# A change to a kernel

A Trainium2 kernel in raw Bass. Each change is traced through the code before it is run; then its result is given, and at the end why.

## The inputs

From the reference program:

~~~python
D_MODEL = 1024
BATCH = 1
SEQ = 256
DEPTH = 2
DEC_BATCH = 8
DEC_SEQ = 4
PAST_LEN = 256
PAGE_SIZE = 128
N_HEADS = 8
HEAD_DIM = D_MODEL // N_HEADS
IDX_HEADS = 8
IDX_DIM = 64
IDX_TOPK = 256
IDX_QBLOCK = 64
ATTN_SCALE = HEAD_DIM ** -0.5
ATTN_SPLITS = (N_HEADS * HEAD_DIM,
               2 * N_HEADS * HEAD_DIM,
               3 * N_HEADS * HEAD_DIM,
               3 * N_HEADS * HEAD_DIM + IDX_HEADS * IDX_DIM,
               3 * N_HEADS * HEAD_DIM + IDX_HEADS * IDX_DIM + IDX_DIM)
ATTN_IN = 3 * N_HEADS * HEAD_DIM + IDX_HEADS * IDX_DIM + IDX_DIM + IDX_HEADS
GM_CHUNK = 128
GM_WIDTH = D_MODEL
GM_GROUPS = 8
GM_GROUP_DIM = GM_WIDTH // GM_GROUPS
D_FF = 2816
N_EXPERTS = 8
TOP_K_EXPERTS = 2
D_FF_EXPERT = 3584
N_ATTN_LAYERS = (DEPTH + 1) // 2
N_GMLP_LAYERS = DEPTH // 2
EPS = 1e-6
NEG = -1e30
kernel_name = 'dsa_gmlp_hybrid_step'
~~~

The reference program's inputs, by name, type and shape:

~~~text
x_prompt: float32 [1, 256, 1024]
x_sample: float32 [8, 4, 1024]
cache_k: float32 [1, 20, 128, 8, 128]
cache_v: float32 [1, 20, 128, 8, 128]
cache_kidx: float32 [1, 20, 128, 64]
page_table: int32 [8, 2]
norm_mix: float32 [2, 1024]
norm_ffn: float32 [2, 1024]
attn_w_in: float32 [1, 1024, 3656]
attn_g_q: float32 [1, 128]
attn_g_k: float32 [1, 128]
attn_g_kidx: float32 [1, 64]
attn_w_out: float32 [1, 1024, 1024]
gm_w_in: float32 [1, 1024, 2048]
gm_ln_g: float32 [1, 1024]
gm_ln_b: float32 [1, 1024]
gm_w_s: float32 [1, 8, 128, 128]
gm_b_s: float32 [1, 8, 128]
gm_w_out: float32 [1, 1024, 1024]
ffn_w_gate: float32 [1, 1024, 2816]
ffn_w_up: float32 [1, 1024, 2816]
ffn_w_down: float32 [1, 2816, 1024]
moe_w_router: float32 [1, 1024, 8]
moe_w_gate: float32 [1, 8, 1024, 3584]
moe_w_up: float32 [1, 8, 1024, 3584]
moe_w_down: float32 [1, 8, 3584, 1024]
~~~

## The kernel

This version passes the check below. Parts that the changes do not touch are left out, as marked.

~~~python
import itertools
from contextlib import ExitStack
import concourse.bass as bass
from concourse import mybir
from concourse.alu_op_type import AluOpType as ALU
F32 = mybir.dt.float32
F32R = mybir.dt.float32r
I32 = mybir.dt.int32
ACT = mybir.ActivationFunctionType
AX = mybir.AxisListType
P = 128
D = 1024
KD = D // P
NP = 256
NSEQ, TS = 8, 4
NS = NSEQ * TS
T = NP + NS
ROWS = [P, P, NS]
H, HD = 8, 128
IH, ID = 8, 64
PAST = 256
PAGES = PAST // P
WS = PAST + TS
TOPK_P, TOPK_S = 64, 65
DFF, DFE = 2816, 3584
NFB = DFF // P
E = 8
CH = 512
NCH = DFE // CH
# ... lines 30 to 36 left out
MAXBLK = (T + P - 1) // P
ITEMS = E * MAXBLK
FAR = 1000.0
V_AT = 11
QU = 4
WRING = 4
NV = 5
WD = 3
GATE, UP, DOWN = range(3)
HALF = SLOT // 2
BODY = []
for _c in range(1, NCH + 1):
    BODY += [(GATE, _c), (UP, _c), (DOWN, _c - 1)]
LAST = BODY[:-3] + BODY[-1:]
PRO = [(GATE, 0), (UP, 0)]
PER_ITEM = len(BODY)
HI = 2 * PER_ITEM
HPRO = 2 * len(PRO)
# ... lines 55 to 58 left out
        self.banks, self.full_sem, self.freed_sem = banks, full, freed
        self.order, self.index = [], {}
    def add(self, name, consumer):
        self.index[name] = len(self.order)
        self.order.append(consumer)
    def ap(self, name):
        return self.banks[self.index[name] % len(self.banks)]
    def full(self, name):
        return self.full_sem, self.index[name] + 1
    def freed(self, name):
        n = self.index[name]
        who = self.order[n]
        return self.freed_sem[who], self.order[:n + 1].count(who)
    def free_sem(self, name):
        return self.freed_sem[self.order[self.index[name]]]
    def room(self, engine, name):
        n = self.index[name] - len(self.banks)
        if n >= 0:
            who = self.order[n]
            engine.wait_ge(self.freed_sem[who], self.order[:n + 1].count(who))
def build(nc, a, out):
    ctx = ExitStack()
    def sem(name):
        return ctx.enter_context(nc.semaphore(name))
    def sb(name, shape, dt=F32, stack=None):
        return (stack or ctx).enter_context(nc.sbuf_tensor(name, shape, dt))
    def both(name, shape, stack=None):
        with ExitStack() as under:
            bits12 = sb(name + "_r", shape, F32R, stack=under)
        return sb(name, shape, stack=stack), bits12
# ... lines 89 to 91 left out
    qix = sb("qix", [P, NSEQ, IH, TS], stack=idx)
    kisq = sb("kisq", [P, T], stack=idx)
    rls = sb("rls", [P, 2, WS], stack=idx)
# ... lines 95 to 105 left out
    iota = sb("iota", [P, P])
# ... lines 107 to 113 left out
    gT = sb("gT", [P, 35], stack=trunk)
    rt = sb("rt", [P, T], stack=trunk)
    rk = sb("rk", [P, 4], stack=trunk)
    early = ExitStack()
    hE, hE_r = both("hE", [P, KD, T], early)
# ... lines 119 to 132 left out
    kiT = sb("kiT", [P, T], stack=early)
# ... lines 134 to 173 left out
    kipT = sb("kipT", [P, NSEQ * PAGES, P], stack=early)
# ... lines 175 to 201 left out
    moe = ExitStack()
# ... lines 203 to 206 left out
    slot_of = sb("slot_of", [P, 3, ITEMS + 1], stack=moe)
    comb = sb("comb", [P, 3, ITEMS + 1], stack=moe)
    cnt_i = sb("cnt_i", [1, 1], I32, stack=moe)
    pick = sb("pick", [P, 3, P], F32R, stack=moe)
    pickT = sb("pickT", [P, 3 * P], F32R, stack=moe)
# ... lines 212 to 220 left out
    ysb, ysbh = both("ysbh", [P, D], moe)
    xgr, ysbl = both("ysbl", [P, D], moe)
    heTh = sb("heTh", [P, CH], F32R, stack=moe)
# ... lines 224 to 228 left out
    ex = sb("ex", [P, 3, E], stack=route)
    cden = sb("cden", [P, 3, 4], stack=route)
    pos = sb("pos", [P, 3, E], stack=route)
    cnt = sb("cnt", [P, 8], stack=route)
    route.close()
    heTl = sb("heTl", [P, CH], F32R, stack=moe)
    he = sb("he", [P, CH], stack=moe)
    xtok = sb("xtok", [P, 3, D], stack=moe)
# ... lines 237 to 239 left out
    wr = sb("wr", [P, KD, E], stack=router_only)
    wrg = sb("wrg", [P, KD, NS], stack=router_only)
# ... lines 242 to 248 stand in the diff
    mine = sb("mine", [P, 3, 2, 2, E], stack=moe)
    first = sb("first", [P, 3, E], stack=moe)
    row_at = sb("row_at", [P, 3, 2], I32, stack=moe)
    slots_from = sb("slots_from", [P, 2], I32, stack=moe)
    slots_to = sb("slots_to", [P, 2], I32, stack=moe)
    ss = sb("ss", [P, 2, 4], stack=moe)
    rtok = sb("rtok", [P, 4], stack=moe)
    moe.close()
    slot_rows = nc.dram_tensor("slot_rows", [ITEMS * P, 2], I32).ap()
    x_rows = nc.dram_tensor("x_rows", [T + P, D], F32).ap()
    z_rows = nc.dram_tensor("z_rows", [T + P, D], F32).ap()
    banks = [ctx.enter_context(nc.psum_tensor(f"bank{i}", [P, 512], F32)) for i in range(8)]
    a_full, a_act, a_dve = sem("a_full"), sem("a_act"), sem("a_dve")
    b_full, b_act, b_dve = sem("b_full"), sem("b_act"), sem("b_dve")
    A = Bank(banks[0:6], a_full, {"act": a_act, "dve": a_dve})
    B = Bank(banks[6:8], b_full, {"act": b_act, "dve": b_dve})
# ... lines 265 to 270 left out
    par_ok, kisq_ok, kiroot, kiT_ok, kip2_ok, kieps_ok = (sem(n) for n in ("par_ok", "kisq_ok", "kiroot", "kiT_ok", "kip2_ok", "kieps_ok"))
    hg_ready = sem("hg_ready")
    score_ok, masked, smask_ok, selw_ok = (sem(n) for n in ("score_ok", "masked", "smask_ok", "selw_ok"))
    qsq, qroot, qk_ok = (sem(n) for n in ("qsq", "qroot", "qk_ok"))
    neg_ok, exp_ok, p_ok = (sem(n) for n in ("neg_ok", "exp_ok", "p_ok"))
    kt_free, part_used = sem("kt_free"), sem("part_used")
    v_head, v_tail, v_used, o_used = (sem(n) for n in ("v_head", "v_tail", "v_used", "o_used"))
    pair_ok, stat_zero, stat_head = (sem(n) for n in ("pair_ok", "stat_zero", "stat_head"))
    qz_ok = sem("qz_ok")
    stored, kv_stored = sem("stored"), sem("kv_stored")
    ln_ok, lnroot, ws_ok, wsS_ok = (sem(n) for n in ("ln_ok", "lnroot", "ws_ok", "wsS_ok"))
    mk_ok, mix_ok, ln_bad = (sem(n) for n in ("mk_ok", "mix_ok", "ln_bad"))
    moe_zero, neg_m1, ex_ok, sel_ok, items_ok = (sem(n) for n in ("moe_zero", "neg_m1", "ex_ok", "sel_ok", "items_ok"))
    d_head, d_tail, p_tail, d_used = (sem(n) for n in ("d_head", "d_tail", "p_tail", "d_used"))
    h_head, h_tail, hh_head, hh_tail = (sem(n) for n in ("h_head", "h_tail", "hh_head", "hh_tail"))
    q_head, q_tail, q_used = sem("q_head"), sem("q_tail"), sem("q_used")
# ... lines 287 to 292 stand in the diff
        ("ss_zero", "ss_ok", "ssum_ok", "rroot", "uT_ok", "wrg_ok"))
    t_full, pg_full, ga_full, sc_full = (sem(n) for n in ("t_full", "pg_full", "ga_full", "sc_full"))
# ... lines 295 to 300 stand in the diff
        ("sg_ok", "he_ok", "heT_ok", "xg_ok", "pickT_ok", "y_ok", "pick_ok", "sc_ok"))
    SCORES = {3 + g: g for g in range(6)}
# ... lines 303 to 307 left out
        A.add(("xt", c), "dve")
    B.add(("ssq", 0), "act")
# ... lines 310 to 316 stand in the diff
    A.add("wrep", "dve")
    for n in range(16):
# ... lines 319 to 331 stand in the diff
            A.add(("vs", 1), "dve")
    B.add(("qkn", 15), "act")
    for half in range(2):
# ... lines 335 to 337 left out
        for half in range(2):
# ... lines 339 to 374 left out
    for half in range(2):
# ... lines 376 to 394 left out
    for half in range(2):
# ... lines 396 to 404 left out
    w_gi, w_go = a["gm_w_in"][0], a["gm_w_out"][0]
    Q0, K0, V0, QI0 = 0, H * HD, 2 * H * HD, 3 * H * HD
# ... lines 407 to 413 stand in the diff
    stream += [(("kp", i), A.full(("ktr", 4 * i + 3, 1))) for i in range(4)]
    stream += [(("vp", i), A.full(("ov", i, 1))) for i in range(4)]
    stream += [(("wo", i), A.full(("wo", 4 * i + 3))) for i in range(2)]
    for i in range(6):
        last = min(4 * i + 3, NFB - 1)
        stream += [(("fg", i), A.full(("fg", last))), (("fu", i), A.full(("fu", last)))]
    for half in range(2):
        for part in range(3):
# ... lines 422 to 436 left out
    for half in range(2):
# ... lines 438 to 441 left out
    for half in range(2):
        for part in range(3):
            quarters += [(("fd", half, part), "rows", q) for q in range(min(8, NFB - 8 * part) // 2)]
    for half in range(2):
# ... lines 446 to 468 left out
    def of_pair(g, pg, e, part, bank=None):
# ... lines 470 to 476 left out
    def arrival(i, g):
        s = expert_slot(g)
        return w_in[s], i * (16 * PER_ITEM // RING) + 16 * (base_count[s] + g // RING + 1)
    def hi_buf(n):
        return wqh[:, n % NH, :] if n else first_hi[:]
    def lo_buf(n):
        return wql[:, n % NH, :]
# ... lines 484 to 487 left out
    def half_of(g, h, ring=ring):
        return ring[expert_slot(g)][:, HALF * h:HALF * h + HALF]
# ... lines 490 to 506 left out
    o_y = out["y_prompt"][0], out["y_sample"].rearrange("b t d -> (b t) d")
# ... lines 508 to 515 left out
    def rows_of(pair, m):
        return pair[0][P * m:P * m + P, :] if m < 2 else pair[1]
    heTh2, heTl2 = (t[:, 0:4, :].rearrange("p k s -> p (k s)") for t in (xgh, xgl))
    block = ctx.enter_context(nc.Block())
    @block.sync
    def _(sp):
# ... lines 522 to 590 left out
        for g, (kind, c) in enumerate(PRO + BODY):
            if g < RING:
                sp.wait_ge(*stream[N0 + g - RING][1])
            else:
                sp.wait_ge(q_tail, U0 + 2 * (g - RING + 1))
            expert_tile(c // NCH, g, kind, c % NCH)
        sp.wait_ge(items_ok, 1)
        last_item = sp.value_load(cnt_i[0:1, 0:1], min_val=E - 1, max_val=ITEMS - 1)
        def expert_body(i, tiles):
            for t, (kind, c) in enumerate(tiles):
                g = len(PRO) + t
                sp.wait_ge(q_tail, i * HI + (U0 + 2 * (g - RING + 1)))
                expert_tile((i + c // NCH) % E, g, kind, c % NCH)
# ... lines 604 to 609 stand in the diff
        def link(ins):
            done[0] += 1
            ins.then_inc(pchain, 1)
            pool.wait_ge(pchain, done[0])
# ... lines 614 to 617 left out
        def select(t, op, fill, base, pattern, cm):
            return nc.gpsimd.affine_select(out=t, in_=t, compare_op=op, fill=fill, base=base, pattern=pattern,
                                           channel_multiplier=cm)
# ... lines 621 to 663 left out
        for part in range(2):
# ... lines 665 to 678 left out
        pool.wait_ge(*A.freed(("go", KD - 1)))
# ... lines 680 to 683 left out
        last = nc.gpsimd.memset(htok[2 * NS:P, 4, :].bitcast(F32), 0.0)
# ... lines 685 to 687 left out
        link(nc.gpsimd.tensor_scalar(ex[:], sel[:], 1.0, -NEG, ALU.subtract, ALU.mult))
        link(nc.gpsimd.tensor_tensor(ex[:], ex[:], lg[:, :, 0:E], ALU.add))
        pool.wait_ge(rroot, 2)
        link(nc.gpsimd.tensor_tensor(cden[:, 0:2, 0], r8[:, 0:2, 0], rtok[:, 0:2], ALU.mult))
        link(nc.gpsimd.tensor_tensor(cden[0:NS, 2, 0:1], r8[0:NS, 2, 0:1], rtok[0:NS, 2:3], ALU.mult))
# ... lines 693 to 715 stand in the diff
        for m in range(3):
            pool.dma_start(x_rows[P * m + P:P * m + P + ROWS[m], :], token_rows(m, 0).bitcast(F32)).then_inc(x_set, 16)
# ... lines 718 to 724 left out
        for m in range(3):
            pool.dma_start(z_rows[P * m + P:P * m + P + ROWS[m], :], xtok[0:ROWS[m], m, :]).then_inc(z_set, 16)
        pool.dma_start(z_rows[0:P, :], xtok[:, 0, :]).then_inc(z_in, 16)
# ... lines 728 to 749 left out
        parts = mine[:].rearrange("p m c k e -> p (m c k) e")
        for n in (4, 2, 1):
# ... lines 752 to 758 stand in the diff
                pool.indirect_dma_start(
                    out=slot_rows, in_=entry[0:ROWS[m], m, choice, :], in_offset=None,
                    out_offset=bass.IndirectOffsetOnAxis(ap=row_at[0:ROWS[m], m, choice:choice + 1], axis=0))\
# ... lines 762 to 771 left out
        def look_up(dst, item, landed):
            pool.sem_inc(looks, 1)
            pool.dma_start(dst[:], slots_of_item[bass.ds(item, 1), :, :].rearrange("o p c -> (o p) c"))\
                .then_inc(landed, 16)
        with pool.Fori(0, last_item) as i:
# ... lines 777 to 779 left out
            pool.wait_ge(ga_full, i * 2 + 2)
            pool.sem_inc(gathers, 1)
            pool.indirect_dma_start(out=xgr[:], out_offset=None, in_=x_rows,
                                    in_offset=bass.IndirectOffsetOnAxis(ap=slots_from[:, 0:1], axis=0)).then_inc(xg_in, 16)
# ... lines 784 to 788 left out
            pool.sem_inc(scatters, 1)
            pool.indirect_dma_start(out=z_rows, out_offset=bass.IndirectOffsetOnAxis(ap=slots_to[:, 0:1], axis=0),
# ... lines 791 to 798 stand in the diff
        done = [0]
        def link(ins):
            done[0] += 1
            ins.then_inc(achain, 1)
            act.wait_ge(achain, done[0])
        def copy(dst, src):
            return nc.scalar.activation(dst, src, ACT.Copy)
        def store(dst, src):
            nonlocal N_STORED
            N_STORED += 1
            act.dma_start(dst, src).then_inc(stored, 16)
        split = [0]
        def heads_before(stop):
            while split[0] < stop:
                n = split[0]
                act.wait_ge(*arrived_at[quarters[n][0]])
                ahead, first = (WRING, 0) if n < F0 else (WD, F0)
                if n >= first + ahead:
                    act.wait_ge(d_used, n - ahead + 1)
                copy(its_heads(n), in_tile(n)).then_inc(d_head, 1)
                split[0] += 1
# ... lines 820 to 843 left out
        nc.scalar.activation(hT[:, 4:8, :], xT[:, 4:8, :], ACT.Square).then_inc(sq_act, 1)
        act.wait_ge(zeros, 1)
        def take_qi(p):
            act.wait_ge(*A.full(("qi", p)))
# ... lines 848 to 852 left out
            last.then_inc(a_act, 1)
        take_qi(0)
        act.wait_ge(*B.full(("ssq", 0)))
        nc.scalar.activation(rt[:], B.ap(("ssq", 0))[:, 0:T], ACT.Sqrt, bias=epst[:, 0:1], scale=1.0 / D)\
          .then_inc(b_act, 1)
# ... lines 858 to 882 stand in the diff
                act.wait_ge(*A.full(("is", g)))
                nc.scalar.activation(rl[:, g, :], A.ap(("is", g))[:], ACT.Relu, scale=ID ** -0.5).then_inc(a_act, 1)
            elif n == V_AT:
                act.wait_ge(*A.full(("vs", 0)))
                copy(tok[:, 2, 0:CH], A.ap(("vs", 0))[:]).then_inc(a_act, 1)
        for n in range(17):
            if n < 16:
# ... lines 890 to 892 left out
                nc.scalar.activation(sq2[:, n % 2, :], A.ap(("qk", n))[:, 0:T], ACT.Square).then_inc(qsq, 1)
                heads_before(n + 1 + WRING)
            if n >= 1:
# ... lines 896 to 899 left out
                nc.scalar.activation(rt2[:, j % 2, :], B.ap(("qkn", j))[:, 0:T], ACT.Sqrt, bias=epst[:, 0:1],
                                     scale=1.0 / HD).then_inc(b_act, 1)
# ... lines 902 to 914 left out
        def exps(u, rows, nh, w):
            act.wait_ge(neg_ok, u + 1)
            for j in range(nh):
                last = nc.scalar.activation(sm[0:rows, u % 2, w * j:w * j + w], sm[0:rows, u % 2, w * j:w * j + w],
                                            ACT.Exp, bias=st[0:rows, 2 * (u % 2), j:j + 1], scale=SCALE,
                                            accum_out=st[0:rows, 2 * (u % 2) + 1, j:j + 1])
# ... lines 921 to 1017 left out
        nc.scalar.activation(rk[0:NS, 2:3], sums[0:NS, T + 2 * E:T + 2 * E + 1], ACT.Sqrt, bias=epst[0:NS, 0:1],
                             scale=1.0 / D)
        nc.scalar.activation(rt[:], sums[:, 0:T], ACT.Sqrt, bias=epst[:, 0:1], scale=1.0 / D).then_inc(b_act, 1)
        for half in range(2):
            heads_before(GV0 + QU * half + QU + WD)
            for m in range(3):
# ... lines 1024 to 1026 left out
                nc.scalar.activation(gv[0:r, m, CH * half:CH * half + CH], A.ap(("gv", m, half))[0:r, :], ACT.Gelu,
                                     scale=rk[0:r, m:m + 1]).then_inc(a_act, 1)
# ... lines 1029 to 1047 left out
        def half_squares(m, half):
            r = ROWS[m]
            out = xtok[0:r, m, CH:D] if half == 0 else squares[0:r, m, :]
            nc.scalar.activation(out, A.ap(("xo", m, half))[0:r, :], ACT.Square,
                                 accum_out=ss[0:r, half, m:m + 1]).then_inc(ss_ok, 1)
# ... lines 1053 to 1077 left out
        for half in range(2):
            if half:
                take_xtok(2, 1)
            for m in range(3):
                act.wait_ge(*A.full(("ho", m, half)))
                r = ROWS[m]
                nc.scalar.activation(token_rows(m, 0)[:, CH * half:CH * half + CH], A.ap(("ho", m, half))[0:r, :], ACT.Copy,
                                     scale=rtok[0:r, m:m + 1]).then_inc(hoh_ok, 1)
        GA_BANK = [banks[7], banks[1]]
        def take_gathered(bank, half):
            return copy(xgh[:, 4 * half:4 * half + 4, :], bank[:].rearrange("p (k s) -> p k s", k=4)).then_inc(xgh_ok, 1)
        def silu(i, c):
            nc.scalar.activation(he[:], banks[c % NCH % 2][:], ACT.Silu).then_inc(sg_ok, 1)
        def take_heT(i, c, dst):
            act.wait_ge(t_full, i * NCH + (c + 1))
# ... lines 1093 to 1108 stand in the diff
        act.wait_ge(items_ok, 1)
        last_item = act.value_load(cnt_i[0:1, 0:1], min_val=E - 1, max_val=ITEMS - 1)
        def act_body(i, tiles):
# ... lines 1112 to 1129 stand in the diff
                    act.wait_ge(ga_full, i * 2 + (half + 3))
                    take_gathered(GA_BANK[half], half)
            if not last:
                act.wait_ge(*after_half(i, halves - 1))
                act.wait_ge(to_in, i * 16 + 16)
            act.wait_ge(z_in, i * 16 + 16)
            for half in range(2):
# ... lines 1137 to 1139 left out
                elif last:
                    act.wait_ge(*after_half(i, halves - 1))
                if last:
                    copy(ysbh[:, part], banks[4 + half][:]).then_inc(yh_ok, 1)
                else:
                    nc.scalar.activation(ysb[:, part], banks[4 + half][:], ACT.Copy,
                                         scale=slots_to[:, 1:2].bitcast(F32))\
                        .then_inc(y_out, 1)
# ... lines 1148 to 1157 stand in the diff
        v = nc.vector
        done = [0]
        def link(ins):
            done[0] += 1
            ins.then_inc(chain, 1)
            dve.wait_ge(chain, done[0])
# ... lines 1164 to 1206 left out
        def take_qi(p):
# ... lines 1208 to 1213 left out
            last.then_inc(a_dve, 1)
# ... lines 1215 to 1220 left out
        for c in range(KD):
            v.tensor_tensor(hN[:, c, :], hE[:, c, :], rt[:], ALU.mult).then_inc(h_ready, 1)
        take_qi(3)
        dve.wait_ge(h_ready, KD)
        v.tensor_copy(hs[:], hN[:, :, NP:T]).then_inc(hs_ok, 1)
# ... lines 1226 to 1239 stand in the diff
        v.tensor_tensor(selw[:, 1, :], selm[:, 1, :], A.ap("wrep")[:, 0:NS], ALU.mult).then_inc(a_dve, 1)
        def take_sample_scores():
            dve.wait_ge(*A.full("isel"))
            v.tensor_copy(scs[:], A.ap("isel")[0:NS, 0:WS]).then_inc(a_dve, 1)
# ... lines 1244 to 1267 left out
        def rounds():
# ... lines 1269 to 1290 left out
            v.tensor_scalar(madd_s[:, PAST:PAST + NS], madd_s[:, PAST:PAST + NS], NEG, None, ALU.add).then_inc(mk_ok, 1)
            yield
        choosing = itertools.chain(scores(), rounds())
        for n in range(16):
            dve.wait_ge(*B.freed(("qkn", n)))
            link(v.reciprocal(rt2[:, n % 2, :], rt2[:, n % 2, :]))
# ... lines 1297 to 1303 stand in the diff
                v.tensor_copy(tok[:, 2, CH:D], A.ap(("vs", 1))[:]).then_inc(a_dve, 1)
            for _ in range(0 if n < 4 else 1 if n < 9 else 2):
# ... lines 1306 to 1308 left out
        for name, dst in (("v", tok), ("kt", ktok)):
            for m in range(3):
                r = ROWS[m]
                dve.wait_ge(*A.full((name, m, 1)))
                v.tensor_copy(dst[0:r, m, CH:D], A.ap((name, m, 1))[0:r, :]).then_inc(a_dve, 1)
        def softmax_in(u, rows, nh, w, bank, mask, freed=a_dve):
# ... lines 1315 to 1364 left out
        halves = []
# ... lines 1366 to 1418 left out
        for half in range(2):
# ... lines 1420 to 1492 left out
        def minus(dst, src, head):
            return v.tensor_tensor(dst, src, head.bitcast(F32), ALU.subtract)
        def tail(i, n):
            dve.wait_ge(q_head, i * HI + (n + 1))
            minus(lo_buf(n), half_of(n // 2, n % 2), hi_buf(n)).then_inc(q_tail, 1)
# ... lines 1498 to 1506 left out
        v.tensor_copy(lg[:, 0:2, 0:E], B.ap("rt")[:, 0:2 * E].rearrange("p (m e) -> p m e", m=2))
        v.tensor_copy(lg[0:NS, 2, 0:E], B.ap("rt")[0:NS, 2 * E:3 * E]).then_inc(b_dve, 1)
# ... lines 1509 to 1545 left out
        v.scalar_tensor_tensor(out=pos[:, 0:2, :], in0=B.ap("pos")[:, 0:2 * E].rearrange("p (m e) -> p m e", m=2),
                               scalar=FAR, in1=sel[:, 0:2, :], op0=ALU.add, op1=ALU.mult)
        v.scalar_tensor_tensor(out=pos[0:NS, 2, :], in0=B.ap("pos")[0:NS, 2 * E:3 * E], scalar=FAR, in1=sel[0:NS, 2, :],
                               op0=ALU.add, op1=ALU.mult).then_inc(b_dve, 1)
        v.tensor_copy(cnt[:, 0:E], B.ap("pos")[:, 3 * E:4 * E]).then_inc(cnt_ok, 1)
# ... lines 1551 to 1568 left out
        dve.wait_ge(many, 2)
        v.tensor_tensor(r8[0:1, 2, 7:8], r8[0:1, 2, 5:6], r8[0:1, 2, 6:7], ALU.add).then_inc(many, 1)
        rows_tail(2, 1)
# ... lines 1572 to 1581 stand in the diff
            part = slice(4 * half, 4 * half + 4)
            minus(xgl[:, part, :], bank[:].rearrange("p (k s) -> p k s", k=4), xgh[:, part, :]).then_inc(xg_ok, 1)
        def hidden(i, c):
            dve.wait_ge(sg_ok, i * NCH + (c + 1))
            v.tensor_tensor(he[:], he[:], banks[2 + c % NCH % 2][:], ALU.mult).then_inc(he_ok, 1)
        def heT_tails(i, c, low, high):
            dve.wait_ge(heTh_ok, i * NCH + (c + 1))
            minus(low, banks[6][:], high).then_inc(heT_ok, 1)
        gathered_tails(banks[6], 0, 1)
# ... lines 1591 to 1597 stand in the diff
        combine()
        dve.wait_ge(items_ok, 1)
        last_item = dve.value_load(cnt_i[0:1, 0:1], min_val=E - 1, max_val=ITEMS - 1)
        def dve_body(i, tiles):
            halves = 2 * len(tiles)
            last = tiles is LAST
            for p in range(3, halves if last else halves + 3):
                ends = last and p == halves - 2
# ... lines 1606 to 1616 stand in the diff
                if p == LAST_PICK and last:
                    dve.wait_ge(ga_full, 2)
# ... lines 1619 to 1621 left out
            for half in range(2 if last else 0):
                part = slice(CH * half, CH * half + CH)
                dve.wait_ge(yh_ok, half + 1)
                minus(ysbl[:, part], banks[4 + half][:], ysbh[:, part]).then_inc(y_ok, 1)
        GA_BANK = [banks[7], banks[1]]
        dve.wait_ge(late_ok, 1)
# ... lines 1628 to 1636 stand in the diff
        mm = nc.tensor.matmul
        tr = nc.tensor.transpose
        def weights(name):
# ... lines 1640 to 1651 left out
        def project(group, tile, col, ready, rhs=hT, k=KD, width=P, ncols=T):
            A.room(pe, group)
            for c in range(k):
                if ready is not None:
                    pe.wait_ge(ready[0], ready[1] + c)
                last = mm(A.ap(group)[0:width, 0:ncols], tile[:, c, col:col + width], rhs[:, c, 0:ncols],
                          start=(c == 0), stop=(c == k - 1))
            last.then_inc(a_full, 1)
# ... lines 1660 to 1686 left out
        def project_tokens_split(name, half, n0, tails, seen=None):
# ... lines 1688 to 1721 left out
        for p in range(4):
            project(("qi", p), w3("qi"), P * p, (hg_ready, 1) if p == 0 else None, hE)
            if p == 1:
                B.room(pe, ("ssq", 0))
                pe.wait_ge(sq_dve, 1)
                mm(B.ap(("ssq", 0))[:, 0:T], ones[:], hT[:, 0, :], start=True, stop=True).then_inc(b_full, 1)
        weights("kiwi")
        kw = w3("kiwi", SMALLW)
        A.room(pe, "wi")
        for m in range(2):
            for c in range(KD):
                mm(A.ap("wi")[:, IH * m:IH * m + IH], hE[:, c, P * m:P * m + P], kw[:, c, 2 * ID:SMALLW],
                   start=(c == 0), stop=(c == KD - 1))
        for c in range(KD):
# ... lines 1736 to 1742 stand in the diff
            for j in range(4):
                last = tr(A.ap(("kipt", q))[:, P * j:P * j + P],
                          kip[:, 4 * q + j, :, :].rearrange("p a d -> p (a d)"), ident[:])
            last.then_inc(a_full, 1)
        A.room(pe, "wrep")
        pe.wait_ge(*A.freed("wi"))
        pe.wait_ge(const, 2)
        mm(A.ap("wrep")[:, 0:NS], rep8[:], wiT[:], start=True, stop=True).then_inc(a_full, 1)
        B.room(pe, "kissq")
        pe.wait_ge(kieps_ok, 1)
        mm(B.ap("kissq")[:, 0:T], ident[:], kieps[:], start=True, stop=False)
# ... lines 1754 to 1780 stand in the diff
                    pe.wait_ge(*A.freed(("iss", g)))
                    last = mm(A.ap("isel")[0:NS, 0:WS], selw[:, g, :], rls[:, g, :], start=(g == 0), stop=(g == 1))
                last.then_inc(a_full, 1)
            if n in SCORES:
                g = SCORES[n]
# ... lines 1786 to 1793 left out
                last.then_inc(a_full, 1)
            if n == V_AT:
                pe.wait_ge(hs_ok, 1)
                for half in range(2):
                    A.room(pe, ("vs", half))
                    weights(("v", half))
                    for c in range(KD):
                        rows = slice(NS * (c % 4), NS * (c % 4) + NS)
# ... lines 1802 to 1814 left out
        for half in range(2):
# ... lines 1816 to 1830 left out
        def keys_dot(n):
# ... lines 1832 to 1836 left out
            for h in range(H):
                g, rows, q0 = h // 4, slice(NS * (h % 4), NS * (h % 4) + NS), NS * (NSEQ * h + b) - TS * b
# ... lines 1839 to 1848 left out
        for h in range(H):
            rows = slice(NS * (h % 4), NS * (h % 4) + NS)
# ... lines 1851 to 1953 left out
        for half in range(2):
# ... lines 1955 to 1974 left out
        for half in range(2):
# ... lines 1976 to 1999 left out
        def router(chunks):
            for c in chunks:
                pe.wait_ge(*A.freed(("go", c)))
            for c in chunks:
                rows = slice(NS * (c % 4), NS * (c % 4) + NS)
# ... lines 2005 to 2045 left out
        for m in range(4):
            r = ROWS[m] if m < 3 else P
            parts = list(range(min(m, 2) + 1)) if m < 3 else [0, 1, 2]
            for k in parts:
                kr = ROWS[k]
                left = upper[0:kr, 0:r] if k == m else ones[0:kr, 0:r]
# ... lines 2052 to 2055 left out
        def gather_columns(half, bank):
            for m, low in ((0, 0), (0, 1), (1, 0), (1, 1), (2, 0)):
# ... lines 2058 to 2061 left out
                rows = token_rows(m, low) if m < 2 else htok[:, 4, :]
# ... lines 2063 to 2066 left out
            last.then_inc(ga_full, 1)
        def turn_rows(half, bank):
            for j in range(4):
                c = 4 * half + j
# ... lines 2071 to 2080 stand in the diff
            w_h, w_l = hi_buf(n), lo_buf(n)
            if kind != DOWN:
                bank = banks[2 * kind + c % NCH % 2][:]
                for j in range(4):
                    k, part = 4 * h + j, slice(CH * j, CH * j + CH)
# ... lines 2086 to 2088 left out
            else:
# ... lines 2090 to 2093 left out
                for j, k in steps:
                    left = slice(P * (2 * h + j), P * (2 * h + j) + P)
# ... lines 2096 to 2114 left out
        for half in range(2):
# ... lines 2116 to 2122 left out
        def pe_body(i, tiles):
            last = tiles is LAST
            for p in range(2 * len(tiles)):
# ... lines 2126 to 2150 left out
                if p in TURN_ROWS and not last:
# ... lines 2152 to 2154 left out
                    else:
                        pe.wait_ge(sg_ok, i * NCH + 6)
                    turn_rows(half, (banks[7], banks[1])[half])
        with pe.Fori(0, last_item) as i:
# ... lines 2159 to 2169 stand in the diff
       "moe_w_up", "moe_w_down"]
OUTS = {
    "y_prompt": (1, NP, D), "y_sample": (NSEQ, TS, D),
    "k_prompt": (1, NP // P, P, H, HD), "v_prompt": (1, NP // P, P, H, HD), "kidx_prompt": (1, NP // P, P, ID),
    "k_sample": (1, NSEQ, TS, H, HD), "v_sample": (1, NSEQ, TS, H, HD), "kidx_sample": (1, NSEQ, TS, ID),
# ... lines 2175 to 2193 left out
~~~

## The check

Each version is built for the chip and then run in the instruction-level simulator with its race detector on. The run must end, and the outputs must be finite and agree with the reference within bounds. A version can fail by a data race, a semaphore race, a deadlock, NaN or inf, wrong values, a read of memory that it has not written, or a refusal by the build. The simulator fills memory that was never written with NaN and refuses most reads of bytes that still belong to an earlier tile.

## Change 1, to the kernel above

~~~diff
--- before.py
+++ after.py
@@ -242,7 +242,7 @@
     lgT = sb("lgT", [P, T], stack=router_only)
     router_only.close()
     wql = sb("wql", [P, NH, HALF], F32R, stack=moe)
-    empty = sb("empty", [P, ITEMS, 2], I32, stack=moe)
+    empty = sb("empty", [ITEMS, P, 2], I32, stack=moe)
     entry = sb("entry", [P, 3, 2, 2], I32, stack=moe)
     flat = sb("flat", [P, 3, E], stack=moe)
     ahead = sb("ahead", [P, 3, E], stack=moe)
@@ -287,6 +287,7 @@
     usq_ok, usum_ok, r_ok, rk_ok, silu_ok, prod_ok, gelu_ok = (sem(n) for n in
         ("usq_ok", "usum_ok", "r_ok", "rk_ok", "silu_ok", "prod_ok", "gelu_ok"))
     late_ok, cnt_ok, dup_ok, many = sem("late_ok"), sem("cnt_ok"), sem("dup_ok"), sem("many")
+    second_hi = sem("second_hi")
     y_half = sem("y_half")
     hs_ok = sem("hs_ok")
     ss_zero, ss_ok, ssum_ok, rroot, uT_ok, wrg_ok = (sem(n) for n in
@@ -295,6 +296,7 @@
     comb_ok, table_set, table_in, from_in, to_in, y_out = (sem(n) for n in
         ("comb_ok", "table_set", "table_in", "from_in", "to_in", "y_out"))
     x_set, z_set, xg_in, z_in, xtok_in = (sem(n) for n in ("x_set", "z_set", "xg_in", "z_in", "xtok_in"))
+    end_stored = sem("end_stored")
     gathers, scatters, looks = sem("gathers"), sem("scatters"), sem("looks")
     heTh_ok, xgh_ok, hoh_ok, yh_ok = (sem(n) for n in ("heTh_ok", "xgh_ok", "hoh_ok", "yh_ok"))
     sg_ok, he_ok, heT_ok, xg_ok, pickT_ok, y_ok, pick_ok, sc_ok = (sem(n) for n in
@@ -310,7 +312,7 @@
     for p in range(4):
         A.add(("qi", p), "act" if p % 2 == 0 else "dve")
     A.add("wi", "dve")
-    A.add("ki", "dve")
+    B.add("ki", "dve")
     B.add("kissq", "act")
     for q in range(4):
         A.add(("kipt", q), "act")
@@ -319,13 +321,14 @@
         A.add(("qk", n), "dve")
         if n:
             B.add(("qkn", n - 1), "act")
-        if n == 0:
+        if n == 1:
             A.add("kio", "act")
-            for g in range(2):
-                A.add(("iss", g), "act")
+            A.add(("iss", 0), "act")
         elif n == 2:
+            A.add(("iss", 1), "act")
+        elif n == 3:
             A.add("isel", "dve")
-        elif n in SCORES:
+        if n in SCORES:
             A.add(("is", SCORES[n]), "act")
         elif n == V_AT:
             A.add(("vs", 0), "act")
@@ -407,7 +410,7 @@
     KI0 = QI0 + IH * ID
     WI0 = KI0 + ID
     SMALLW = 2 * ID + IH
-    stream = [("qi", A.full(("qi", 3))), ("kiwi", A.full("ki"))]
+    stream = [("qi", A.full(("qi", 3))), ("kiwi", B.full("ki"))]
     stream += [(("q", i), A.full(("qk", 4 * i + 3))) for i in range(2)]
     stream += [(("k", i), A.full(("qk", 8 + 4 * i + 3))) for i in range(2)]
     stream += [(("v", i), A.full(("v", 2, i))) for i in range(2)]
@@ -604,6 +607,9 @@
         with sp.Fori(1, last_item) as i:
             expert_body(i, BODY)
         expert_body(last_item, LAST)
+        sp.wait_ge(sc_ok, 5)
+        sp.dma_start(o_y[1][:, 0:CH], xtok[0:NS, 2, 0:CH]).then_inc(end_stored, 16)
+        sp.wait_ge(end_stored, 16)
     @block.gpsimd
     def _(pool):
         done = [0]
@@ -693,23 +699,24 @@
         link(nc.gpsimd.tensor_scalar(cden[0:NS, 2, 0:1], cden[0:NS, 2, 0:1], -1.0, None, ALU.mult))
         nc.gpsimd.tensor_scalar(cden[:, 0:2, 0], cden[:, 0:2, 0], -1.0, None, ALU.mult).then_inc(neg_m1, 1)
         pool.wait_ge(neg_m1, 1)
+        pool.wait_ge(*arrival(0, 1))
+        pool.wait_ge(*A.freed(("go", KD - 1)))
+        nc.gpsimd.tensor_copy(hi_buf(2), half_of(1, 0)).then_inc(second_hi, 1)
+        pool.wait_ge(second_hi, 1)
         nc.gpsimd.memset(comb[:], 0.0).then_inc(moe_zero, 1)
         nc.gpsimd.memset(empty[:].bitcast(F32), 0.0)
         link(nc.gpsimd.memset(pickT[:].bitcast(F32), 0.0))
         nc.gpsimd.iota(first[:], [[0, 3], [P, E]], base=0, channel_multiplier=0, allow_small_or_imprecise_dtypes=True)
-        nc.gpsimd.iota(empty[:, :, 0], [[0, ITEMS]], base=0, channel_multiplier=1)
+        nc.gpsimd.iota(empty[:, :, 0], [[1, P]], base=0, channel_multiplier=0)
         for choice in range(2):
             last = nc.gpsimd.iota(entry[:, :, choice, 0], [[P, 3]], base=P, channel_multiplier=1)
         link(last)
-        for q in range(4):
-            part = slice(q * ITEMS // 4, (q + 1) * ITEMS // 4)
-            pool.dma_start(slot_rows.rearrange("(i p) c -> p i c", p=P)[:, part, :], empty[:, part, :])\
-                .then_inc(table_set, 16)
+        pool.dma_start(slot_rows.rearrange("(i p) c -> i p c", p=P), empty[:]).then_inc(table_set, 16)
         pool.wait_ge(items_ok, 1)
-        for m in range(3):
-            r = ROWS[m]
-            for blk in range(1, MAXBLK):
-                last = nc.gpsimd.tensor_scalar(slot_of[0:r, m, E * blk:E * blk + E], pos[0:r, m, :], -FAR - P * blk, None, ALU.add)
+        for blk in range(1, MAXBLK):
+            nc.gpsimd.tensor_scalar(slot_of[:, 0:2, E * blk:E * blk + E], pos[:, 0:2, :], -FAR - P * blk, None, ALU.add)
+        for blk in range(1, MAXBLK):
+            last = nc.gpsimd.tensor_scalar(slot_of[0:NS, 2, E * blk:E * blk + E], pos[0:NS, 2, :], -FAR - P * blk, None, ALU.add)
         link(last)
         nc.gpsimd.tensor_copy(slot_of[NS:2 * NS, 2, E:ITEMS], slot_of[0:NS, 2, E:ITEMS]).then_inc(late_ok, 1)
         pool.wait_ge(hoh_ok, 6)
@@ -752,7 +759,7 @@
             two(parts[:, :, 0:n], parts[:, :, 0:n], parts[:, :, n:2 * n], ALU.add)
         nc.gpsimd.tensor_copy(row_at[:], mine[:, :, :, 0, 0])
         link(nc.gpsimd.tensor_copy(entry[:, :, :, 1].bitcast(F32), mine[:, :, :, 1, 0]))
-        pool.wait_ge(table_set, 16 * 4)
+        pool.wait_ge(table_set, 16)
         for m in range(3):
             for choice in range(2):
                 pool.sem_inc(looks, 1)
@@ -791,8 +798,11 @@
                                     in_=ysb[:], in_offset=None, compute_op=ALU.add).then_inc(z_in, 16)
         pool.wait_ge(z_in, last_item * 16 + 16)
         pool.sem_inc(scatters, 1)
-        for m in range(3):
-            pool.dma_start(xtok[0:ROWS[m], m, :], z_rows[P * m + P:P * m + P + ROWS[m], :]).then_inc(xtok_in, 16)
+        for m in range(2):
+            pool.dma_start(xtok[:, m, :], z_rows[P * m + P:P * m + 2 * P, :]).then_inc(xtok_in, 16)
+        for half in range(2):
+            pool.dma_start(xtok[NS * half:NS * half + NS, 2, 0:CH], z_rows[3 * P:3 * P + NS, CH * half:CH * half + CH])\
+                .then_inc(xtok_in, 16)
     @block.scalar
     def _(act):
         nonlocal N_STORED
@@ -858,25 +868,25 @@
         take_qi(2)
         act.wait_ge(sq_dve, 1)
         h_heads(h_ready, 0, hN)
-        heads_before(2)
-        act.wait_ge(*A.full("ki"))
-        nc.scalar.activation(kisq[:], A.ap("ki")[:, 0:T], ACT.Square).then_inc(kisq_ok, 1)
-        heads_before(3)
+        heads_before(WRING)
+        act.wait_ge(*B.full("ki"))
+        nc.scalar.activation(kisq[:], B.ap("ki")[:, 0:T], ACT.Square).then_inc(kisq_ok, 1)
         for q in range(4):
             act.wait_ge(*A.full(("kipt", q)))
             copy(kipT[:, 4 * q:4 * q + 4, :], A.ap(("kipt", q))[:].rearrange("p (a s) -> p a s", a=4)).then_inc(a_act, 1)
         act.wait_ge(*B.full("kissq"))
         nc.scalar.activation(rt[:], B.ap("kissq")[:, 0:T], ACT.Sqrt, scale=1.0 / P).then_inc(b_act, 1)
         def take_indexer(n):
-            if n == 0:
+            if n == 1:
                 act.wait_ge(*A.full("kio"))
                 kio = A.ap("kio")[:, 0:3 * P].rearrange("p (m d) -> p m d", m=3)
                 copy(kitok[:, 0:2, :], kio[:, 0:2, 0:ID])
                 copy(kitok[0:NS, 2, :], kio[0:NS, 2, 0:ID]).then_inc(a_act, 1)
-                for g in range(2):
-                    act.wait_ge(*A.full(("iss", g)))
-                    nc.scalar.activation(rls[:, g, :], A.ap(("iss", g))[:, 0:WS], ACT.Relu, scale=ID ** -0.5)\
-                      .then_inc(a_act, 1)
+            if n in (1, 2):
+                g = n - 1
+                act.wait_ge(*A.full(("iss", g)))
+                nc.scalar.activation(rls[:, g, :], A.ap(("iss", g))[:, 0:WS], ACT.Relu, scale=ID ** -0.5)\
+                  .then_inc(a_act, 1)
             elif n in SCORES:
                 g = SCORES[n]
                 act.wait_ge(h_tail, KD)
@@ -1093,16 +1103,19 @@
             copy(dst, banks[6][:]).then_inc(heTh_ok, 1)
         act.wait_ge(*B.full("rt"))
         head(0, 1)
-        for half in range(2):
-            act.wait_ge(ga_full, half + 1)
-            take_gathered(banks[6 + half], half)
-        for n in range(2, HPRO + 3):
+        act.wait_ge(ga_full, 1)
+        take_gathered(banks[6], 0)
+        act.wait_ge(neg_m1, 1)
+        for m in range(3):
+            nc.scalar.activation(ex[0:ROWS[m], m, :], ex[0:ROWS[m], m, :], ACT.Exp, bias=cden[0:ROWS[m], m, 0:1],
+                                 scale=rtok[0:ROWS[m], m:m + 1], accum_out=cden[0:ROWS[m], m, 1:2]).then_inc(ex_ok, 1)
+        act.wait_ge(ga_full, 2)
+        take_gathered(banks[7], 1)
+        act.wait_ge(second_hi, 1)
+        act.sem_inc(q_head, 1)
+        act.wait_ge(*arrival(0, 1))
+        for n in range(3, HPRO + 3):
             head(0, n)
-            if n == HPRO:
-                act.wait_ge(neg_m1, 1)
-                for m in range(3):
-                    nc.scalar.activation(ex[0:ROWS[m], m, :], ex[0:ROWS[m], m, :], ACT.Exp, bias=cden[0:ROWS[m], m, 0:1],
-                                         scale=rtok[0:ROWS[m], m:m + 1], accum_out=cden[0:ROWS[m], m, 1:2]).then_inc(ex_ok, 1)
             if n == HPRO:
                 act.wait_ge(q_used, U0 + 2)
                 silu(0, 0)
@@ -1112,18 +1125,20 @@
             halves = 2 * len(tiles)
             last = tiles is LAST
             for p in range(3, halves if last else halves + 3):
+                if last and p == halves - 1:
+                    take_heT(i, NCH - 1, heTh2)
                 head(i, HPRO + p)
                 kind, c = BODY[p // 2 % PER_ITEM]
-                if p < halves and tiles[p // 2][0] == DOWN and (p % 2 == 0 or tiles[p // 2] == LAST[-1] and last):
+                if p < halves and p % 2 == 0 and tiles[p // 2][0] == DOWN:
                     c = tiles[p // 2][1]
-                    if c < NCH - 1 or not last or p % 2:
-                        take_heT(i, c, heTh2 if c == NCH - 1 and last else heTh[:])
                     if c < NCH - 1 or not last:
+                        take_heT(i, c, heTh[:])
                         act.wait_ge(*after_half(i, place(GATE, c + 1)))
                         silu(i, c + 1)
                 if p == TURN_PICK + 2 and last:
                     act.wait_ge(pg_full, 1)
-                    copy(pickT[:, 0:T], banks[7][:, 0:T]).then_inc(pickT_ok, 1)
+                    copy(pickT[:, 0:NP], banks[7][:, 0:NP])
+                    copy(pickT[:, NP + NS:NP + 2 * NS], banks[7][:, NP:T]).then_inc(pickT_ok, 1)
                 if p in TAKE and not last:
                     half = TAKE[p]
                     act.wait_ge(*after_half(i, place(UP, NCH - 1, half)))
@@ -1148,10 +1163,12 @@
         with act.Fori(0, last_item) as i:
             act_body(i, BODY)
         act_body(last_item, LAST)
-        for k in range(6):
-            m, part = k % 3, slice(CH * (k // 3), CH * (k // 3) + CH)
+        for k in range(4):
+            m, part = k % 2, slice(CH * (k // 2), CH * (k // 2) + CH)
             act.wait_ge(sc_ok, k + 1)
-            store(rows_of(o_y, m)[:, part], xtok[0:ROWS[m], m, part])
+            store(rows_of(o_y, m)[:, part], xtok[:, m, part])
+        act.wait_ge(sc_ok, 5)
+        store(o_y[1][:, CH:D], xtok[NS:2 * NS, 2, 0:CH])
         act.wait_ge(stored, 16 * N_STORED)
     @block.vector
     def _(dve):
@@ -1226,14 +1243,14 @@
         dve.wait_ge(*A.full("wi"))
         v.tensor_scalar(wi[:], A.ap("wi")[:, 0:2 * IH].rearrange("p (m h) -> p m h", m=2), IH ** -0.5, None, ALU.mult)
         v.tensor_scalar(wiT[:], A.ap("wi")[0:IH, 64:64 + NS], IH ** -0.5, None, ALU.mult).then_inc(a_dve, 1)
-        dve.wait_ge(*A.full("ki"))
+        dve.wait_ge(*B.full("ki"))
         for c in range(KD):
             dve.wait_ge(h_head, c + 1)
             v.tensor_tensor(hE_r[:, c, :], hN[:, c, :], hT_r[:, c, :].bitcast(F32), ALU.subtract).then_inc(h_tail, 1)
         dve.wait_ge(*B.freed("kissq"))
         link(v.reciprocal(rt[:], rt[:]))
-        v.scalar_tensor_tensor(out=kiT[:], in0=A.ap("ki")[:, 0:T], scalar=gT[:, 34:35], in1=rt[:],
-                               op0=ALU.mult, op1=ALU.mult).then_inc(a_dve, 1)
+        v.scalar_tensor_tensor(out=kiT[:], in0=B.ap("ki")[:, 0:T], scalar=gT[:, 34:35], in1=rt[:],
+                               op0=ALU.mult, op1=ALU.mult).then_inc(b_dve, 1)
         dve.wait_ge(*A.freed("wi"))
         dve.wait_ge(*A.full("wrep"))
         v.tensor_tensor(selw[:, 0, :], selm[:, 0, :], A.ap("wrep")[:, 0:NS], ALU.mult)
@@ -1297,7 +1314,7 @@
             dst, g = (qT, 32) if n < 8 else (kT, 33)
             v.scalar_tensor_tensor(out=dst[:, n % 8, :], in0=A.ap(("qk", n))[:, 0:T], scalar=gT[:, g:g + 1],
                                    in1=rt2[:, n % 2, :], op0=ALU.mult, op1=ALU.mult).then_inc(a_dve, 1)
-            if n == 2:
+            if n == 3:
                 take_sample_scores()
             if n == V_AT:
                 dve.wait_ge(*A.full(("vs", 1)))
@@ -1572,10 +1589,10 @@
         dve.wait_ge(many, 3)
         v.tensor_scalar(cnt_i[0:1, 0:1], r8[0:1, 2, 7:8], float(E - 1), None, ALU.add).then_inc(items_ok, 1)
         def add_back(i, k, bank):
-            m, half = k % 3, k // 3
+            m, half, r = (k % 2, k // 2, P) if k < 4 else (2, 0, 2 * NS)
             dve.wait_ge(sc_full, k + 1)
-            x = xtok[0:ROWS[m], m, CH * half:CH * half + CH]
-            v.scalar_tensor_tensor(out=x, in0=bank[0:ROWS[m], :], scalar=comb[0:ROWS[m], m, bass.ds(i, 1)],
+            x = xtok[0:r, m, CH * half:CH * half + CH]
+            v.scalar_tensor_tensor(out=x, in0=bank[0:r, :], scalar=comb[0:r, m, bass.ds(i, 1)],
                                    in1=x, op0=ALU.mult, op1=ALU.add).then_inc(sc_ok, 1)
         def gathered_tails(bank, half, n):
             dve.wait_ge(xgh_ok, n)
@@ -1591,7 +1608,11 @@
         tail(0, 1)
         gathered_tails(banks[7], 1, 2)
         for n in range(2, HPRO + 3):
-            tail(0, n)
+            if n == 2:
+                dve.wait_ge(second_hi, 1)
+                minus(lo_buf(n), half_of(1, 0), hi_buf(n)).then_inc(q_tail, 1)
+            else:
+                tail(0, n)
         dve.wait_ge(q_used, U0 + HPRO)
         hidden(0, 0)
         dve.wait_ge(moe_zero, 3)
@@ -1606,11 +1627,13 @@
                 if ends:
                     dve.wait_ge(*after_half(i, place(UP, NCH - 1)))
                     hidden(i, NCH - 1)
+                if last and p == halves - 1:
+                    heT_tails(i, NCH - 1, heTl2, heTh2)
                 tail(i, HPRO + p)
-                if p < halves and tiles[p // 2][0] == DOWN:
+                if p < halves and p % 2 == 0 and tiles[p // 2][0] == DOWN:
                     c = tiles[p // 2][1]
-                    if p % 2 == (1 if last and c == NCH - 1 else 0):
-                        heT_tails(i, c, *((heTl2, heTh2) if last and c == NCH - 1 else (heTl[:], heTh[:])))
+                    if c < NCH - 1 or not last:
+                        heT_tails(i, c, heTl[:], heTh[:])
                 if p % 6 == 0 and p >= 6 and not ends:
                     dve.wait_ge(*after_half(i, place(UP, p // 6)))
                     hidden(i, p // 6)
@@ -1628,9 +1651,10 @@
         dve.wait_ge(comb_ok, 1)
         with dve.Fori(0, last_item) as i:
             dve_body(i, BODY)
+        link(v.tensor_copy(comb[NS:2 * NS, 2, 1:ITEMS + 1], comb[0:NS, 2, 1:ITEMS + 1]))
         dve_body(last_item, LAST)
-        dve.wait_ge(xtok_in, 16 * 3)
-        for k in range(6):
+        dve.wait_ge(xtok_in, 16 * 4)
+        for k in range(5):
             add_back(last_item + 1, k, banks[END_BANK[k]])
     @block.tensor
     def _(pe):
@@ -1736,7 +1760,10 @@
             last = mm(A.ap("wi")[0:IH, 64:64 + NS], kw[:, c, 2 * ID:SMALLW], hE[:, c, NP:T],
                       start=(c == 0), stop=(c == KD - 1))
         last.then_inc(a_full, 1)
-        project("ki", kw, 0, None, hE)
+        B.room(pe, "ki")
+        for c in range(KD):
+            last = mm(B.ap("ki")[:, 0:T], kw[:, c, 0:P], hE[:, c, :], start=(c == 0), stop=(c == KD - 1))
+        last.then_inc(b_full, 1)
         pe.wait_ge(kip2_ok, 1)
         for q in range(4):
             A.room(pe, ("kipt", q))
@@ -1754,27 +1781,27 @@
         pe.wait_ge(kisq_ok, 1)
         mm(B.ap("kissq")[:, 0:T], ones[:], kisq[:], start=False, stop=True).then_inc(b_full, 1)
         def indexer(n):
-            if n == 0:
+            if n == 1:
                 A.room(pe, "kio")
-                pe.wait_ge(*A.freed("ki"))
+                pe.wait_ge(*B.freed("ki"))
                 for m in range(3):
                     last = tr(A.ap("kio")[0:ROWS[m], P * m:P * m + P], kiT[:, P * m:P * m + ROWS[m]], ident[:])
                 last.then_inc(a_full, 1)
                 pe.wait_ge(*A.freed(("qi", 2)))
                 pe.wait_ge(*A.freed(("qi", 3)))
-                for g in range(2):
-                    A.room(pe, ("iss", g))
-                    for j in range(4):
-                        b = 4 * g + j
-                        rows = A.ap(("iss", g))[NS * j:NS * j + NS, :]
-                        q = qix[:, b, :, :].rearrange("p h t -> p (h t)")
-                        pe.wait_ge(*A.freed(("kipt", b // 2)))
-                        mm(rows[:, 0:PAST], q, kipT[:, 2 * b:2 * b + 2, :].rearrange("p a s -> p (a s)"),
-                           start=True, stop=True)
-                        last = mm(rows[:, PAST:WS], q, kiT[:, NP + TS * b:NP + TS * b + TS], start=True, stop=True)
-                    last.then_inc(a_full, 1)
-                return
-            if n == 2:
+            if n in (1, 2):
+                g = n - 1
+                A.room(pe, ("iss", g))
+                for j in range(4):
+                    b = 4 * g + j
+                    rows = A.ap(("iss", g))[NS * j:NS * j + NS, :]
+                    q = qix[:, b, :, :].rearrange("p h t -> p (h t)")
+                    pe.wait_ge(*A.freed(("kipt", b // 2)))
+                    mm(rows[:, 0:PAST], q, kipT[:, 2 * b:2 * b + 2, :].rearrange("p a s -> p (a s)"),
+                       start=True, stop=True)
+                    last = mm(rows[:, PAST:WS], q, kiT[:, NP + TS * b:NP + TS * b + TS], start=True, stop=True)
+                last.then_inc(a_full, 1)
+            if n == 3:
                 A.room(pe, "isel")
                 pe.wait_ge(*A.freed("wrep"))
                 for g in range(2):
@@ -2071,10 +2098,14 @@
                 last = tr(bank[:, P * j:P * j + P], xgr[:, P * c:P * c + P], ident[:])
             last.then_inc(ga_full, 1)
         def scatter(k, bank):
-            m, half = k % 3, k // 3
+            m, half = k % 2, k // 2
             part, left = slice(CH * half, CH * half + CH), pickT[:, P * m:P * m + P]
             mm(bank[:], left, ysbh[:, part], start=True, stop=False)
             mm(bank[:], left, ysbl[:, part], start=False, stop=True).then_inc(sc_full, 1)
+        def scatter_samples(half, bank):
+            part, left = slice(CH * half, CH * half + CH), pickT[:, NP + NS * (1 - half):NP + NS * (1 - half) + 2 * NS]
+            mm(bank[0:2 * NS, :], left, ysbh[:, part], start=(half == 0), stop=False)
+            return mm(bank[0:2 * NS, :], left, ysbl[:, part], start=False, stop=(half == 1))
         def half_tile(i, n, kind, c, last_item=False):
             h = n % 2
             pe.wait_ge(q_tail, i * HI + (U0 + n + 1))
@@ -2159,11 +2190,14 @@
             pe_body(i, BODY)
         pe_body(last_item, LAST)
         pe.wait_ge(pickT_ok, 1)
-        for k in range(6):
-            pe.wait_ge(y_ok, k // 3 + 1)
-            scatter(k, banks[END_BANK[k]])
+        for half in range(2):
+            pe.wait_ge(y_ok, half + 1)
+            for m in range(2):
+                scatter(2 * half + m, banks[END_BANK[2 * half + m]])
+            last = scatter_samples(half, banks[END_BANK[4]])
+        last.then_inc(sc_full, 1)
     return ctx
-END_BANK = [0, 1, 2, 3, 6, 7]
+END_BANK = [0, 1, 2, 3, 6]
 INS = ["x_prompt", "x_sample", "cache_k", "cache_v", "cache_kidx", "page_table", "norm_mix", "norm_ffn",
        "attn_w_in", "attn_g_q", "attn_g_k", "attn_g_kidx", "attn_w_out", "gm_w_in", "gm_ln_g", "gm_ln_b",
        "gm_w_s", "gm_b_s", "gm_w_out", "ffn_w_gate", "ffn_w_up", "ffn_w_down", "moe_w_router", "moe_w_gate",
~~~

### Trace

1. Hunks, in order.
- `empty` becomes `[ITEMS, P, 2]`, new semaphores `second_hi` and `end_stored`.
- `ki` moves from bank list A (banks 0-5) to B (banks 6-7). `kio`/`iss0` move to n=1, `iss1` to n=2, `isel` to n=3. The stream waits on `B.full("ki")`.
- SP gains a final store of `xtok[0:NS,2,0:CH]`.
- Pool copies `hi_buf(2)`, fills the table with one DMA, and fuses the `slot_of` ops. It reads xtok back in four DMAs.
- ACT takes heads to `WRING` early, moves the exps forward, signals `q_head` with `sem_inc`, moves the last `take_heT`, splits the `pickT` copy and stores four blocks plus one.
- DVE: `kiT` read from B, `isel` at n=3, five `add_back`, n=2 tail on `second_hi`, a copy of `comb` to partitions 32-63, last `heT_tails` moved.
- PE: `ki` on B, indexer spread out, `scatter_samples`, `END_BANK` of five.

2. Constants: T=288, MAXBLK=3, ITEMS=24. `empty` is 24 partitions by 1024 B, against 192 B per partition before, so 832 B more on every partition. The other sizes are partly left out, so no total can be formed. Later `moe` buffers shift by 832 B, and the neighbours beneath them are not all printed.

3. Table contents. Before, `empty[p,i,0]=p`, written to row i*128+p. Now iota `[[1, P]]` with channel_multiplier 0 gives `empty[i,p,0]=p`, and the DMA uses `"(i p) c -> i p c"`: the same row holds the same value. Column 1 stays zero. The memset, the linked `pickT` memset and the iotas precede `link(last)`, and each core rewrites only its own partitions. One DMA gives 16, and the wait is now 16. The count agrees.

4. B order: ssq 0 (bank 6), ki 1 (bank 7), kissq 2 (bank 6), qkn0 3 (bank 7). PE emits ssq, ki, kissq, so `b_full` values 1, 2, 3 match. `B.room("ki")` needs nothing. `B.room("kissq")` needs ssq freed by ACT, already issued. qkn0 needs ki freed, `b_dve` 1, from the `kiT` operation. That waits on kissq freed by ACT, whose Sqrt follows kipt 0..3, all emitted by PE before n=0. No cycle.

5. Can ACT and DVE collide in the ki bank? ACT squares it and increments `kisq_ok`; PE waits on that before finishing kissq; ACT frees kissq; only then does DVE read bank 7. Ordered.

6. A order, relative to qi0=0: wi 4, kipt 5-8, wrep 9, qk0 10, qk1 11, kio 12, iss0 13, qk2 14, iss1 15, qk3 16, isel 17, is0 18, qk4 19, is1 20, qk5 21. Rooms with six banks: kio needs kipt1, iss0 kipt2, qk2 kipt3, iss1 wrep, qk3 needs qk0, isel needs qk1, is0 needs kio, is1 needs qk2, qk6 (23) needs isel. The list places qkn(n-1) at iteration n, so qk1's normalisation input appears by iteration 2 and qk2's by iteration 3, before their banks are wanted. DVE takes isel after qk3, matching the list.

7. ACT: `take_indexer(1)` does kio then iss0, n=2 does iss1, 3..8 the SCORES. The list says kio, iss0, iss1, is0: the same. The call lines are left out, but the printed bodies match PE's order. `isel` at n=3 waits on iss0 and iss1 freed.

8. `heads_before(WRING)` handles n=0..3; `n >= first + ahead` is 4, so no `d_used` wait is entered. It waits on arrivals only, and PE's ki does not depend on ACT there.

9. The second hi buffer. Pool waits `arrival(0, 1)`, then copies `half_of(1,0)` and increments `second_hi`. DVE waits `second_hi` before the subtraction and `q_tail`. PE waits on `q_tail` at U0+3, so the hi buffer is ordered. SP refills that ring slot only after the n=3 tail, later on DVE. ACT drops head 2, and an explicit `arrival(0, 1)` precedes head 3, which reads the other half of that tile.

10. Is `act.sem_inc(q_head, 1)` a hazard? It is a sequencer instruction, and the Trainium skill's PSUM page says such an increment can fire while earlier engine work is in flight. Could DVE's `tail(0,1)`, waiting for 2, be met by head 0 plus this increment? DVE first runs `gathered_tails(banks[6], 0, 1)`, which needs `xgh_ok` 1, and that comes from an ACT instruction after head 1. ScalarE is strict FIFO, so head 1 is done. For `tail(0,3)`, 4 needs heads 0, 1, the increment and head 3; head 4 follows head 3. `tail(0,0)` stands in omitted lines, so its ordering with this increment is not visible. Data is safe where printed; the detector's view is a residual risk.

11. Early exps: they need `neg_m1`, which Pool gives before waiting on the arrival and after `rroot`, both independent of later ACT work. `ex` and `cden` were written under `link` or before `neg_m1`. `heTl` overlays `ex` and is first written by DVE later, after `late_ok`. Pool's merged `slot_of` ops cover the same 128 and 32 rows.

12. `pickT` columns: 0:256 prompt, 288:320 samples, the rest zeros from the linked memset (the tile is 384 wide). Half 0 takes 288:352, [samples, zeros]; half 1 takes 256:320, [zeros, samples]. Both write bank 6 rows 0:64. The first matmul alone has start. Rows 0:32 receive half 0 plus zeros, rows 32:64 zeros plus half 1. Other groups between use banks 2 and 3, so no written-bits are cleared.

13. Is bank 6 free by then? ACT's and DVE's last reads, in `take_heT` and `heT_tails`, precede `y_ok`, which PE awaits. Banks 2 and 3 were read by `hidden` earlier.

14. Final add: `xtok[32:64,2,0:512]` holds z_rows columns 512:1024; `comb[32:64,2,1:25]` is copied from partitions 0:32 and linked. The index last_item+1 lies in 1..24. Four DMAs make 64, and the wait is `16 * 4`. `sc_full` receives four from `scatter` and one from the sample group, five in total. PE emits them in order k=0..4.

15. Stores: ACT stores k=0..3 and the upper sample half from partitions 32:64; SP waits `sc_ok` 5, stores the lower half and waits 16. All of y is covered once.

16. Last heT: at p=halves-1 ACT copies before its head and DVE subtracts before its tail, and only then. `hidden(i, NCH-1)` runs at halves-2, before it. Moving the pair ahead takes it from behind the last head and tail, and puts these behind its waits on `t_full` and `heTh_ok`. For p odd the former branch applied only to this case, so no other trip is lost.

17. The B shift flips parity for later B names, while MoE uses fixed banks 6 and 7. `cnt_ok` follows the last read of `pos`; PE's waits before its gathers are left out, so nothing is concluded.

18. No fault is established. The riskiest new access is the Pool-written `hi_buf(2)` with its sequencer increment, closed by DVE's `second_hi` and `xgh_ok` waits. Residual risk is in the hidden overlays and bank parity. The forecast is that the version passes.

Verdict before the run: it passes the check (chance of passing: 66 in 100).

### Result

The version passed the check. It also gave the right result on a Trainium2 chip.

## Why change 1 passed

A near version failed with a semaphore race:

~~~text
SemaphoreRace: Activation (I-2517) increments semaphore 180:q_head from 4 to 5 and is not ordered after DVE (I-4313)'s wait for it >= 4, which can be met by Pool (I-1349) (incremented it to 3) and also by this update: on hardware the wait may pass after either.
~~~

From that version to this one:

~~~diff
--- before.py
+++ after.py
@@ -704,5 +704,4 @@
         nc.gpsimd.tensor_copy(hi_buf(2), half_of(1, 0)).then_inc(second_hi, 1)
         pool.wait_ge(second_hi, 1)
-        pool.sem_inc(q_head, 1)
         nc.gpsimd.memset(comb[:], 0.0).then_inc(moe_zero, 1)
         nc.gpsimd.memset(empty[:].bitcast(F32), 0.0)
@@ -1113,4 +1112,6 @@
         act.wait_ge(ga_full, 2)
         take_gathered(banks[7], 1)
+        act.wait_ge(second_hi, 1)
+        act.sem_inc(q_head, 1)
         act.wait_ge(*arrival(0, 1))
         for n in range(3, HPRO + 3):
~~~

The delicate place is `q_head`, whose count must stand for heads in order although head 2 is now copied by Pool. In this version every printed increment of `q_head` comes from ACT: `act.wait_ge(second_hi, 1)`, `act.sem_inc(q_head, 1)`, then heads 3 onward. The DVE wait for 4 in `tail(0, 3)` therefore needs heads 0 and 1, the substitute increment and head 3, and head 4 comes later on the same queue. DVE takes head 2 through `second_hi` itself.

The near version had `pool.sem_inc(q_head, 1)` instead, and ACT did not wait for it. DVE's `second_hi` wait covers Pool's copy but not that later increment. Pool's increment and ACT's heads could arrive in either order, so ACT (I-2517) could supply the count that DVE (I-4313) waits for as >= 4. That is the reported pair. The rule behind the message, for increments of 1 and a wait that the waiter's earlier waits do not already show met: an increment that a wait does not count must be ordered after that wait or after the increments that the wait counts.

By the printed code, either way to 4 still needs head 3, so for that wait the data looks safe; the near version on a chip is not run.

An ACT `sem_inc` does not on its own prove earlier engine work complete, as the Trainium skill's PSUM page says of sequencer instructions. For head 1 the `xgh_ok` wait before `tail(0, 1)` covers that.

The trace in hindsight. The forecast was right. Step 10 decided it: it counted the increments behind the waits for 2 and 4 and closed them with `xgh_ok` and ACT's order. It treated the sequencer increment as the danger, and did not say that issuing it from ACT is what orders it ahead of head 3's increment. The result settles its doubt about the detector's view of that increment, and the pass leaves no fault reported in the shifted bank parity of step 17. Step 11 rested on left-out lines for the overlay of `ex` by `heTl`, step 10 left `tail(0, 0)` open, and step 2 could form no total.

To carry over. When one engine takes over a piece of work that another engine counted on a semaphore in increments of 1, check for each wait on that semaphore which the waiter's earlier waits do not already show met that every increment which the wait does not count is ordered after the wait or after the increments that it counts, and that the consumer is ordered after the moved work.
